# A change to a kernel

A Trainium2 kernel in raw Bass. Each change is traced through the code before it is run; then its result is given, and at the end why.

## The inputs

From the reference program:

~~~python
D_MODEL = 1024
BATCH = 1
SEQ = 256
DEPTH = 1
GRID_W = 64
CTX_LEN = 256
N_MOD = 6
EPS = 1e-6
F_GROUPS = 8
F_GROUP_DIM = 128
F_WIDTH = F_GROUPS * F_GROUP_DIM
D_INNER = 2 * D_MODEL
HEAD_DIM = 64
N_HEADS = D_INNER // HEAD_DIM
N_GROUPS = 4
HEADS_PER_GROUP = N_HEADS // N_GROUPS
D_STATE = 128
BC_WIDTH = N_GROUPS * D_STATE
CONV_K = 5
CHUNK = 128
N_EXPERTS = 32
TOP_K = 4
D_FF = D_MODEL
SWIGLU_LIMIT = 7.0
SWIGLU_ALPHA = 1.702
MOE_BLOCK = 128
OFF_X = 0
OFF_BF = OFF_X + D_INNER
OFF_BB = OFF_BF + BC_WIDTH
OFF_DT = OFF_BB + BC_WIDTH
OFF_CF = OFF_DT + 2 * N_HEADS
OFF_CB = OFF_CF + BC_WIDTH
OFF_Z = OFF_CB + BC_WIDTH
OFF_F = OFF_Z + D_INNER
OFF_GF = OFF_F + F_WIDTH
OFF_GS = OFF_GF + D_MODEL
IN_COLS = OFF_GS + D_MODEL
XB_CH = OFF_DT
CONV_CH = XB_CH + 2 * BC_WIDTH
DEPTH_2 = 2
GROUP = D_MODEL // N_GROUPS
CHUNK_2 = 64
HGRN_HEADS = 4
GLA_HEADS = 4
GLA_KEY = GROUP // (2 * GLA_HEADS)
GLA_GATE_RANK = 16
GLA_GATE_NORM = 16.0
RWKV_HEADS = 4
RWKV_DECAY_RANK = 64
def setup_inputs(seed=0):
    out = dict(first_inputs(seed))
    for name, value in second_inputs(seed + 1).items():
        if name != "x":
            out[name + "_2"] = value
    return out
def setup_inputs(seed=0):
    import zlib
    import numpy as np
    out = dict(_drawn_inputs(seed))
    spreads = {}
    factors = {'ctx': 2.69,
     'c_ctx': 2.869,
     'conv_b': 4.05,
     'ssd_norm_w': 2.67,
     'b_router': 3.187,
     'b_gate_up': 8.0,
     'b_down': 6.454,
     'ln1_g_2': 2.701,
     'ln2_g_2': 3.417,
     'ln2_b_2': 3.505,
     'hgrn_lb_logits_2': 5.695,
     'hgrn_norm_g_2': 22.452,
     'gla_gate_b_2': 7.056,
     'gla_norm_g_2': 23.291,
     'rwkv_w2_2': 7.322,
     'rwkv_a0_2': 6.337,
     'rwkv_k_k_2': 26.453,
     'rwkv_k_a_2': 7.441,
     'rwkv_r_k_2': 5.085,
     'rwkv_lnx_g_2': 22.822,
     'rwkv_lnx_b_2': 31.46,
     'rwkv_v0_2': 8.0,
     'rwkv_v1_2': 3.509,
     'rwkv_v2_2': 3.426}
    for name, (base, spread) in spreads.items():
        noise = np.random.default_rng([zlib.crc32(name.encode()), seed]).standard_normal(out[name].shape)
        drawn = base * np.exp(spread * noise) if base else spread * noise
        out[name] = jnp.asarray(drawn.astype(out[name].dtype))
    for name, factor in factors.items():
        out[name] = (out[name] * factor).astype(out[name].dtype)
    return out
~~~

## The kernel

This version passes the check below. Parts that the changes do not touch are left out, as marked.

~~~python
import concourse.bass as bass
from concourse import mybir
from contextlib import ExitStack
import numpy as np
F32 = mybir.dt.float32
ALU = mybir.AluOpType
ACT = mybir.ActivationFunctionType
D = 1024
KT = D // 128
N = 256
NHEAD = 32
D_IN = 2048
XB = 3072
OFF_DT, OFF_CF, OFF_Z, OFF_F, OFF_GF, OFF_GS = 3072, 3136, 4160, 6208, 7232, 8256
# ... lines 15 to 27 left out
FILL, _at = {}, 0
for _n, _k in FILLS:
# ... lines 30 to 35 stand in the diff
        ("rwkv_k_k_2", 4), ("rwkv_k_a_2", 4), ("rwkv_r_k_2", 4), ("rwkv_lnx_g_2", 4), ("rwkv_lnx_b_2", 4),
        ("rwkv_v0_2", 2), ("mu0", 8), ("mu1", 8), ("mus", 2), ("hgrn_norm_g_2", 2), ("gla_norm_g_2", 2)]
COL, _at = {}, 0
for _n, _k in VECS:
    COL[_n] = _at
    _at += _k
NTAB = (_at + 127) // 128
# ... lines 43 to 79 left out
def vector_rows(a):
    def rows(ap):
# ... lines 82 to 85 left out
    def add(at, ap, lo=0):
# ... lines 87 to 98 left out
        elif name in ("hgrn_norm_g_2", "gla_norm_g_2"):
# ... lines 100 to 104 left out
class Visit:
# ... lines 106 to 109 left out
    def unit(self, j):
        n = self.base * 9 + 2 + 9 * self.s + j
        return n % 6, (n // 6 + 1) * 32 if self.i is None else self.i * 96 + (n // 6 + 1) * 32
# ... lines 113 to 125 left out
def build(nc, a, out, where1, where2):
    ctx = ExitStack()
    with ctx:
# ... lines 129 to 131 left out
        def S(name):
            if name not in sems:
                sems[name] = ctx.enter_context(nc.semaphore(name))
            return sems[name]
        P = [ctx.enter_context(nc.psum_tensor(f"P{i}", [128, 512], F32)) for i in range(8)]
# ... lines 137 to 144 left out
        def k1(n):
            at, w = where1[n]
            return C1[:, at:at + w]
        def reg(at, *dims):
            v = R[:, at:at + int(np.prod(dims))]
            if len(dims) == 2:
                v = v.rearrange("p (a b) -> p a b", a=dims[0])
            if len(dims) == 3:
                v = v.rearrange("p (a b c) -> p a b c", a=dims[0], b=dims[1])
            return v
        hT = reg(0, KT, 2 * N)
        XT = reg(4096, 4, D_IN)
        BT = reg(12288, 4, 1024)
# ... lines 158 to 164 stand in the diff
        csil = reg(SCR + 2064, 2, 512)
        xload = reg(12288, 4, D)
        vload = reg(20480, NTAB, 128)
        modR = reg(24576, 2, 512)
        A1 = reg(SCR, 1024)
        EX = reg(SCR + 1024, 1024)
# ... lines 171 to 181 left out
        dtb = sb("dtb", [128, 64])
        n1s = sb("n1s", [128, 2 * KT])
# ... lines 184 to 197 stand in the diff
        sqb = reg(0, KT, N)
        WX = reg(2048, 6, 2048)
# ... lines 200 to 333 left out
        def proj(ap, c0, w):
            return [(w4(ap, 0, 512, c0, c0 + w), 4, w), (w4(ap, 512, 1024, c0, c0 + w), 4, w)]
        def down(ap, kt, n):
            out = [(w4(ap, 128 * kt, 128 * (kt + min(2, n)), 0, D), min(2, n), D)]
            if n > 2:
                out.append((w4(ap, 128 * (kt + 2), 128 * (kt + n), 0, D), n - 2, D))
            return out
        w_in = a["w_in"][0]
        xb_units = [proj(w_in, c0, 512) for c0 in (*range(0, XB, 512), OFF_CF, OFF_CF + 512)]
# ... lines 343 to 353 stand in the diff
            t0, t1 = CHUNKS2[c]
            return TILES2[t0][0], TILES2[t1 - 1][0] + TILES2[t1 - 1][1] - TILES2[t0][0]
# ... lines 356 to 363 stand in the diff
                     (f"gate{l}", 1), (f"vt{l}", 2), (f"gnA{l}", 1), (f"gnB{l}", 1), (f"sd{l}", 3),
                     (f"rot{l}", 2), (f"rv{l}", 1), (f"rs{l}", 4), (f"ro{l}", 1), (f"rnA{l}", 1), (f"rnB{l}", 1),
                     (f"out{l}", 4), (f"laA{l}", 1), (f"laB{l}", 1)]
            if l:
                jobs += [("rt1", 2), ("ht1", 4), ("rkn1", 1), ("xm", 8)]
            jobs += [(f"lbA{l}", 1), (f"lbB{l}", 1)]
        jobs += [("fin", 8)]
        START, at = {}, 0
        for name, k in jobs:
            START[name] = at
            at += k
# ... lines 375 to 380 stand in the diff
        def a_units(e):
            g, d = one_expert(a["w_gate_up"], e), one_expert(a["w_down"], e)
            return [proj(g, 512 * i, 512) for i in range(4)] + [down(d, 4 * i, 4) for i in range(2)]
# ... lines 384 to 388 left out
        def dense_halves(e):
# ... lines 390 to 392 left out
            for c0 in range(0, off, 256):
                w = min(256, off - c0)
# ... lines 395 to 401 stand in the diff
        def scalar(name, l):
            first = [x for x in ACTS if x not in ("lb_sig", "vm_sig")]
            return len(first) + ACTS.index(name) + 1 if l else first.index(name) + 1
        def mixed(name, l):
            return len(STEPS) * l + STEPS.index(name) + 1
# ... lines 407 to 451 left out
        def wait(eng, name, value):
            if not isinstance(value, int) or value > 0:
                eng.wait_ge(S(name), value)
        @block.sync
        def _(sp):
            cu = Count()
            def load(unit):
                slot = cu.n % 3
                if cu.n >= 3:
                    sp.wait_ge(S("unit_used"), cu.value(cu.n - 2))
# ... lines 462 to 470 left out
            def m_sweep(p):
                v0 = Visit(8 * p, None, 0)
                wait(sp, "m_pe", 88 * p)
                if p == 0:
                    sp.wait_ge(S("unit_used"), max(n for n in range(cu.n) if n % 3 == 0) + 1)
                m_load(v0, -2, 0, 0)
                if p == 0:
                    sp.wait_ge(S("unit_used"), max(n for n in range(cu.n) if n % 3 == 1) + 1)
                m_load(v0, -1, 1, 0)
                for x in visits8(sp, p):
                    e, first = x.expert(), x.i is None and x.s == 0
                    if first and p == 0:
                        sp.wait_ge(S("unit_used"), max(n for n in range(cu.n) if n % 3 == 2) + 1)
# ... lines 484 to 486 left out
                    if first and p == 0:
                        sp.wait_ge(S("mm_free"), START["out1"] + 4)
# ... lines 489 to 519 left out
            def a_sweep(p):
                v0 = Visit(NEXP * p, None, 0)
                wait(sp, "a_pool", v0.at(18, 0))
                if p == 0:
                    sp.wait_ge(S("unit_used"), cu.n - 2)
# ... lines 525 to 527 left out
                if p == 0:
                    sp.wait_ge(S("unit_used"), cu.n - 1)
                a_load(0, 1)
                if p == 0:
                    sp.wait_ge(S("unit_used"), cu.n)
# ... lines 533 to 578 left out
            sp.wait_ge(S("mm_free"), at)
# ... lines 580 to 582 left out
        def _(pe):
            cu, tick, ffc = Count(), Count(), Count()
            ident = k1("ident")
            def mm(out, lhsT, rhs, start=True, stop=True):
                return nc.tensor.matmul(out, lhsT, rhs, start=start, stop=stop, skip_group_check=True)
            def turn(out, in_):
                return nc.tensor.transpose(out, in_, ident[0:in_.shape[0], 0:in_.shape[0]])
            def unit():
                n = cu.n
                cu.n += 1
                extra = 0 if cu.i is None else cu.i * (cu.per // 3 * 32)
                pe.wait_ge(S(f"w_loaded{n % 3}"), extra + 32 * (n // 3 + 1))
                return n
            def wproj(n, w, k, c0, c1):
                return WS[:, 2 * (n % 3) + k // 4, (k % 4) * w + c0:(k % 4) * w + c1]
            def wdown(n, k, m):
                return WS[:, 2 * (n % 3) + k // 2, (k % 2) * D + 128 * m:(k % 2) * D + 128 * m + 128]
            def job(stage, i):
                n = START[stage] + i
                assert n == tick.n, (stage, i, n, tick.n)
# ... lines 603 to 609 stand in the diff
                return psum(stage, n)
# ... lines 611 to 615 left out
            def done(last):
                last.then_inc(S("mm_done"), 1)
            def unit_used():
                pe.wait_ge(S("mm_done"), tick.n)
                pe.sem_inc(S("unit_used"), 1)
            def empty_all():
                pe.wait_ge(S("mm_free"), tick.n)
# ... lines 623 to 628 left out
            def eight(stage, rhs):
                for u in range(2):
                    n = unit()
                    for j in range(4):
                        b = job(stage, 4 * u + j)
                        done(columns(b[:, 0:N], n, 512, 128 * j, 128 * j + 128, rhs))
                    unit_used()
# ... lines 636 to 640 left out
            def slices(stage, src, each):
# ... lines 642 to 644 left out
                pe.wait_ge(S("mm_free"), n - 3)
# ... lines 646 to 649 left out
            def squared(stage, src, n):
                slices(stage, src, lambda k: pe.wait_ge(S("squares"), KT * n + k + 1))
            pe.wait_ge(S("consts"), 16)
            pe.wait_ge(S("xin"), 32)
# ... lines 654 to 661 left out
            def mod_unit(u):
# ... lines 663 to 668 left out
                last.then_inc(S("unit_used"), 1)
# ... lines 670 to 694 left out
            def turn_tile(j):
                pe.wait_ge(S("conv_out"), j + 1)
                if j >= 2:
                    pe.wait_ge(S("turn_free"), j - 1)
# ... lines 699 to 701 left out
            for j in range(32):
# ... lines 703 to 714 left out
                done(last)
# ... lines 716 to 718 left out
                    turn_mod(3 + j // 4)
# ... lines 720 to 725 stand in the diff
            for c in range(4):
                for k in range(KT):
                    last = mm(b[:, 64 * c:64 * c + 64], hT[:, k, 128 * c:128 * c + 128], wproj(n, 64, k, 0, 64),
# ... lines 729 to 734 stand in the diff
                for q, (f, r) in enumerate((("TU", "TL"), ("SL", "SU"), ("ones", "ones"))):
# ... lines 736 to 741 stand in the diff
                d, step, c, g = SSD[i]
                tk = slice(128 * (c - 2), 128 * (c - 2) + 128)
                pe.wait_ge(S("A1_ready"), nx + 1)
                if nx:
                    pe.wait_ge(S("CB_ready"), nx)
                    pe.wait_ge(S("EX_ready"), nx)
                mm(P[4][:, 0:128], Bf[:, 4 * d + g, tk], Cf[:, 4 * d + g, tk])
                for h in range(8):
                    last = mm(P[5 + h // 4][:, 128 * (h % 4):128 * (h % 4) + 128], A1[:, 128 * h:128 * h + 128],
                              k1("TL" if d else "TU"))
                last.then_inc(S("seg_done"), 1)
# ... lines 753 to 773 stand in the diff
                        pe.wait_ge(S("dg_used"), nx)
                    for h in range(8):
# ... lines 776 to 803 stand in the diff
                        last = mm(acc(m), wdown(n, k, m), YT[:, 4 * u + k, :],
                                  u == 0 and k == 0 and m % 2 == 0, u == 3 and k == 3)
# ... lines 806 to 828 stand in the diff
            def router(i, ne, src):
                pe.wait_ge(S("router"), ROUTW[i])
                for c in range(2):
                    b = job(f"rt{i}", c)
# ... lines 833 to 1048 left out
                        pe.sem_inc(S("unit_used"), 1)
# ... lines 1050 to 1081 left out
                        pe.sem_inc(S("unit_used"), 1)
# ... lines 1083 to 1087 left out
                        pe.sem_inc(S("unit_used"), 1)
            def flat(x):
                return x.rearrange("p a b -> p (a b)")
            for l in range(2):
# ... lines 1092 to 1134 left out
                for i in range(8):
                    b = job(f"lm{l}", i)
                    h, q = i // 2, i % 2
                    hp, t, tk = slice(64 * (h % 2), 64 * (h % 2) + 64), h // 2, slice(128 * q, 128 * q + 128)
# ... lines 1139 to 1164 left out
                for c in range(4):
                    q, o = c // 2, slice(64 * (c % 2), 64 * (c % 2) + 64)
                    tk, n = slice(64 * c, 64 * c + 64), 4 * l + c
                    pe.wait_ge(S("S_ready"), 5 * l + c + 1)
                    fresh = True
                    for r in range(2):
                        for h in range(4):
                            hp, t, hv = slice(64 * (h % 2), 64 * (h % 2) + 64), h // 2, slice(64 * h, 64 * h + 64)
# ... lines 1173 to 1184 left out
                    for h in range(4):
                        hv = slice(64 * h, 64 * h + 64)
# ... lines 1187 to 1191 left out
                    for r in range(2):
                        for h in range(4):
                            hp, t, hv = slice(64 * (h % 2), 64 * (h % 2) + 64), h // 2, slice(64 * h, 64 * h + 64)
# ... lines 1195 to 1259 left out
                for h in range(8):
                    hp, hv = slice(64 * (h % 2), 64 * (h % 2) + 64), slice(64 * h, 64 * h + 64)
# ... lines 1262 to 1272 left out
                wo = [unit(), unit()]
# ... lines 1274 to 1294 left out
                for h in range(4):
                    hp, hv = slice(64 * (h % 2), 64 * (h % 2) + 64), slice(64 * h, 64 * h + 64)
# ... lines 1297 to 1346 left out
            def mark(ins, name):
                c = counts.setdefault(name, Count())
                c.n += 1
                ins.then_inc(S(name), 1)
                eng.wait_ge(S(name), c.value(c.n))
# ... lines 1352 to 1356 left out
        def _(dve):
# ... lines 1358 to 1362 left out
            def F(n, ins):
                ins.then_inc(S("mm_free"), 1)
                dve.wait_ge(S("mm_free"), n + 1)
            def ready(stage, i=0):
                n = START[stage] + i
                dve.wait_ge(S("mm_done"), n + 1)
                return n, psum(stage, n)
            def tt(out, a_, b_, op=ALU.mult):
                return v.tensor_tensor(out=out, in0=a_, in1=b_, op=op)
# ... lines 1372 to 1395 left out
            def mod_row(u):
                dve.wait_ge(S("unit_used"), u + 1 if u < 4 else 2 * u - 2)
# ... lines 1398 to 1420 left out
            for j in range(32 + 2):
                if j % 4 == 0 and j > 0:
                    mod_row(3 + j // 4)
                if j < 32:
                    sl = slice(0, 2) if j < 24 else slice(1, 2)
                    dve.wait_ge(S("mm_free"), START["xb"] + j + 1)
# ... lines 1427 to 1450 left out
                    mark(v.tensor_copy(dst, P[4 + i % 2][:, :].rearrange("p (c n) -> p c n", c=4)), "turn_free")
            mod_table(4, 12)
            dve.wait_ge(S("rows"), 48)
# ... lines 1454 to 1462 left out
            dve.wait_ge(S("mm_free"), START["seg"] + 4)
# ... lines 1464 to 1470 stand in the diff
                    dve.wait_ge(S("seg_done"), nx + 1)
                    mark(tt(CBm, P[4][:, 0:128], k1("TL" if d else "TU")), "CB_ready")
                    dve.wait_ge(S("EX_ready"), nx + 1)
                    if nx:
                        dve.wait_ge(S("dg_done"), nx)
                    mark(tt(MT.rearrange("p (h l) -> p h l", h=8), EX.rearrange("p (h l) -> p h l", h=8), over(8, CBm)),
                         "MT_ready")
                    dve.wait_ge(S("yo_done"), nx + 1)
                    mark(tt(YO.rearrange("p (h e) -> p h e", h=8), P[0][:, :].rearrange("p (h e) -> p h e", h=8),
                            ea[:, c, hs].unsqueeze(2).to_broadcast([128, 8, 64])), "yo_used")
                    V(tt(yg, yg, YO, ALU.add))
# ... lines 1482 to 1505 stand in the diff
            for i in range(8):
# ... lines 1507 to 1531 stand in the diff
                    mark(ins, "mix_step")
            for m in range(8):
                n, b = ready("wo", m)
# ... lines 1535 to 1613 left out
            def a_sweep(p):
                def step(ins, name, value):
# ... lines 1616 to 1629 left out
                if p == 0:
                    for name in ("a_u64f", "a_u32f", "a_t64c", "a_y64f", "a_y32f"):
                        dve.sem_inc(S(name), 1)
                    dve.wait_ge(S("mm_free"), START["xs"] + 16)
# ... lines 1634 to 1754 left out
            for l in range(2):
# ... lines 1756 to 1849 left out
                for lev in range(LEVELS + 1):
                    m = 2 * (LEVELS * l + lev)
                    for s_ in range(2):
                        four = slice(4 * s_, 4 * s_ + 4)
# ... lines 1854 to 2015 left out
        def _(act_):
            mark, note = marker(act_)
            roots = [0]
            def fn(out, in_, f, **kw):
                return nc.scalar.activation(out, in_, f, **kw)
            def A(ins):
                mark(ins, "act")
            def F(n, ins):
                ins.then_inc(S("mm_free"), 1)
                act_.wait_ge(S("mm_free"), n + 1)
            def ready(stage, i=0):
                n = START[stage] + i
                act_.wait_ge(S("mm_done"), n + 1)
                return n, psum(stage, n)
# ... lines 2030 to 2052 left out
            act_.dma_start(xload[:, 0:2, :], a["ctx"][0].rearrange("(c p) d -> p c d", p=128)).then_inc(S("xin"), 16)
            act_.dma_start(xload[:, 2:4, :], a["x"][0].rearrange("(c p) d -> p c d", p=128)).then_inc(S("xin"), 16)
# ... lines 2055 to 2060 left out
            for dst, src in ((dtb[:, :], a["dt_bias"]), (av, a["a_log"])):
                act_.dma_start(dst, src.rearrange("a b c -> a (b c)").to_broadcast([128, 64])).then_inc(S("rows"), 16)
            act_.dma_start(dskip, a["d_skip"].to_broadcast([128, 32])).then_inc(S("rows"), 16)
# ... lines 2064 to 2070 left out
            for j in range(33):
# ... lines 2072 to 2079 left out
                if j >= 1:
                    i = j - 1
                    act_.wait_ge(S("conv_done"), i + 1)
                    if i >= 2:
                        act_.wait_ge(S("turned"), min(i - 1, 24))
# ... lines 2085 to 2124 stand in the diff
            inverse_root(iv)
            shift(h2, h2, 0, lambda k: modT[:, 24 + k, 0:1], "h2_ready")
# ... lines 2127 to 2143 left out
            def a_sweep(p):
                def gate(x, n):
                    act_.wait_ge(S("a_gl64"), x.at(1, n + 1))
                    fn(sg64, gl64, ACT.Sigmoid, scale=1.702).then_inc(S("a_sg64"), 1)
                def gate_low(x, n):
                    act_.wait_ge(S("a_g32"), x.at(1, n + 1))
                    wait(act_, "a_act32", x.at(1, n))
                    fn(gl32[0:64, :], P[1][64:128, :], ACT.Copy).then_inc(S("a_shg"), 1)
                def gate_sig(x, n):
                    act_.wait_ge(S("a_gl32"), x.at(1, n + 1))
                    fn(sg32[0:64, :], gl32[0:64, :], ACT.Sigmoid, scale=1.702).then_inc(S("a_sg32"), 1)
                v0 = Visit(NEXP * p, None, 0)
                if p == 0:
                    act_.sem_inc(S("a_t32c"), 1)
# ... lines 2158 to 2162 left out
                for x in visits(act_, p):
                    act_.wait_ge(S("a_u32"), x.at(1, 1))
                    fn(ul32[0:64, :], P[3][64:128, :], ACT.Copy).then_inc(S("a_shu"), 1)
                    act_.wait_ge(S("a_t32"), x.at(1, 1))
                    fn(aT32, P[5][:, 0:256], ACT.Copy).then_inc(S("a_t32c"), 1)
# ... lines 2168 to 2173 left out
                    fn(ys32[0:64, :], P[7][64:128, :], ACT.Copy).then_inc(S("a_shy"), 1)
            def m_sweep(p):
# ... lines 2176 to 2185 left out
                for x in visits8(act_, p):
# ... lines 2187 to 2205 left out
                    wait(act_, "m_yfree", x.at(1, 0))
# ... lines 2207 to 2221 left out
            def project(l, upto):
                while held[0] < 32 * l + upto:
# ... lines 2224 to 2226 left out
                    fn(PT[0:w, ORDER2[j], :], P[j % 2][0:w, 0:N], ACT.Copy).then_inc(S("p_free"), 1)
# ... lines 2228 to 2231 left out
            for l in range(2):
# ... lines 2233 to 2245 left out
                act_.wait_ge(S("mm_free"), START[f"kkn{l}"] + 1)
# ... lines 2247 to 2261 left out
                        project(l, tiles("tk"))
# ... lines 2263 to 2293 left out
                def decays(i):
                    n, d = SPANS[i], df[i % 2]
                    act_.wait_ge(S("gl_diff"), 8 * l + i)
                    left, right = halves(d, n)
                    A(fn(right, halves(cum, n)[1] if n == 64 else right, ACT.Exp))
                    mark(fn(left, left, ACT.Exp, scale=-1.0), "gl_exp")
# ... lines 2300 to 2335 left out
        def _(pool):
# ... lines 2337 to 2340 left out
            def tt(out, a_, b_, op=ALU.mult):
                return g_.tensor_tensor(out=out, in0=a_, in1=b_, op=op)
            def over(k, x):
                return x.unsqueeze(1).to_broadcast([128, k, x.shape[1]])
# ... lines 2345 to 2354 stand in the diff
                hs = slice(32 * d + 8 * g, 32 * d + 8 * g + 8)
                if nx:
                    pool.wait_ge(S("seg_done"), nx)
                mark(tt(A1.rearrange("p (h l) -> p h l", h=8), dA[:, c, hs].unsqueeze(2).to_broadcast([128, 8, 128]),
                        over(8, k1("SU" if d else "SL"))), "A1_ready")
# ... lines 2360 to 2375 stand in the diff
                    nx += 1
            pool.wait_ge(S("squares"), KT)
# ... lines 2378 to 2382 left out
            pool.wait_ge(S("mm_free"), START["ht0"] + 4)
# ... lines 2384 to 2392 left out
            def a_sweep(p):
                def offset(e):
                    return pool.value_load(offs[0:1, bass.ds(e + 32 * p, 1)], min_val=0, max_val=NEXP * 32)
                def turn(value):
                    wait(pool, "a_pool", value)
                    pool.sem_inc(S("a_pool"), 1)
# ... lines 2399 to 2408 left out
                if p == 0:
                    pool.sem_inc(S("a_yfree"), 1)
                    pool.wait_ge(S("cnt_ready"), 1)
                    pool.wait_ge(S("mm_free"), START["xs"] + 8)
                wait(pool, "a_u32", v0.at(1, 0))
                columns(v0, 0, v0.at(18, 0))
                pool.wait_ge(S("a_brow"), v0.at(16, 16))
                wait(pool, "a_gl32", v0.at(1, 0))
                spread(v0, 0, 1)
                columns(v0, 1, v0.at(18, 10))
                wait(pool, "a_act32", v0.at(1, 0))
                spread(v0, 1, 6)
                if p == 0:
                    pool.wait_ge(S("mm_free"), START["xs"] + 16)
                for x in visits(pool, p):
# ... lines 2424 to 2443 left out
                    pool.sem_inc(S("a_yfree"), 1)
            def m_sweep(p):
# ... lines 2446 to 2451 left out
                if p == 0:
                    pool.wait_ge(S("cnt_ready"), 2)
                    pool.wait_ge(S("mm_free"), START["xm"] + 8)
                v0 = Visit(8 * p, None, 0)
                wait(pool, "m_pe", 88 * p)
                columns(v0, 0)
                columns(v0, 1)
                for x in visits8(pool, p):
# ... lines 2460 to 2472 left out
                    pool.sem_inc(S("m_yfree"), 1)
# ... lines 2474 to 2564 left out
~~~

## The check

Each version is built for the chip and then run in the instruction-level simulator with its race detector on. The run must end, and the outputs must be finite and agree with the reference within bounds. A version can fail by a data race, a semaphore race, a deadlock, NaN or inf, wrong values, a read of memory that it has not written, or a refusal by the build. The simulator fills memory that was never written with NaN and refuses most reads of bytes that still belong to an earlier tile.

## Change 1, to the kernel above

~~~diff
--- before.py
+++ after.py
@@ -30,6 +30,19 @@
     FILL[_n] = (_at, _at + _k)
     _at += _k
 assert _at == 8 * len(ORDER2)
+FRONT = ([("gs", m) for m in range(8)] + [("u", i) for i in range(4)] + [("z", 0), ("z", 1)]
+         + [("f1", f) for f in range(4)] + [("z", 2), ("z", 3)] + [("f1", f) for f in range(4, 8)]
+         + [("z", 4), ("z", 5)] + [("f2", i) for i in range(4)] + [("z", 6), ("z", 7)] + [("gf", m) for m in range(8)])
+FRONT_MM = [(j, k) for j, (kind, _) in enumerate(FRONT) for k in range({"f1": 2, "f2": 4}.get(kind, 8))]
+PARTS1 = ([("dt", 24), ("seg1", 8), ("seg3", 12)]
+          + [((g, q), k) for g, ks in enumerate(([10, 10, 5, 5, 5, 5, 6, 6], [3] * 8, [3] * 8, [3] * 6 + [7, 7]))
+             for q, k in enumerate(ks)]
+          + [("end1", 16), ("end2", 8), ("end3", 56)])
+PART1, _at = {}, 0
+for _n, _k in PARTS1:
+    PART1[_n] = (_at, _at + _k)
+    _at += _k
+assert _at == len(FRONT_MM)
 VECS = [("b_mod", 48), ("norm1_w", 8), ("norm2_w", 8), ("conv_w", 160), ("conv_b", 32),
         ("ssd_norm_w", 16), ("final_norm_w", 8), ("ln1_g_2", 16), ("ln1_b_2", 16), ("ln2_g_2", 16),
         ("ln2_b_2", 16), ("hgrn_lb_logits_2", 4), ("gla_gate_b_2", 2), ("rwkv_w0_2", 4), ("rwkv_a0_2", 4),
@@ -158,7 +171,7 @@
         Bf = reg(16384, 8, N)
         Cf = reg(18432, 8, N)
         Y = reg(20480, 2, D_IN)
-        H = reg(24576, 2, 4, 512)
+        H = reg(24576, 2, 2, 512)
         SCR = 28672
         craw = reg(SCR, 2, 2, 260)
         cacc = reg(SCR + 1040, 2, 512)
@@ -184,14 +197,16 @@
         cs = sb("cs", [128, 2 * KT])
         st = sb("st", [128, 16])
         inv = ea.rearrange("p c h -> p (c h)")[:, 0:512]
-        zs = reg(SCR, 2, 512)
         junk = reg(SCR + 1024, 2048)
-        YT = reg(4096, 16, N)
-        GT = reg(8192, KT, N)
-        MX = reg(10240, KT, N)
-        U = reg(12288, 2, D)
-        V_ = reg(14336, 8, 512)
-        UT = reg(18432, 8, N)
+        zt = reg(SCR, 2, N)
+        zs = [BT[:, :, 512 * i:512 * i + 128] for i in range(2)]
+        YT = reg(12288, 16, N)
+        GS = hT[:, :, 0:N]
+        GF = [Bf[:, t, :] for t in (0, 1, 2, 4, 5, 6)] + [Cf[:, t, :] for t in range(2)]
+        MX = reg(24576, KT, N)
+        U = reg(26624, 2, D)
+        V_ = [XT[:, f % 4, 512 * (f // 4):512 * (f // 4) + 512] for f in range(8)]
+        UT = [XT[:, i, 1024:1536] for i in range(4)]
         SPB = 2048 + 32 * N + 2048 + a["const2"].shape[1]
         B0 = SPB
         h2 = reg(0, KT, N)
@@ -343,11 +358,11 @@
         units1 = ([proj(a["w_mod"][0], 512 * i, 512) for i in range(4)]
                   + [u for i in range(8) for u in (xb_units[i], proj(a["w_mod"][0], 512 * (4 + i), 512))]
                   + [proj(w_in, OFF_DT, 64)]
-                  + [proj(w_in, OFF_Z + 512 * i, 512) for i in range(4)]
-                  + [down(a["w_ssd_out"][0], 4 * i, 4) for i in range(4)]
                   + [proj(w_in, OFF_GS + 512 * i, 512) for i in range(2)]
                   + [proj(w_in, OFF_F + 512 * i, 512) for i in range(2)]
+                  + [proj(w_in, OFF_Z + 512 * i, 512) for i in range(4)]
                   + [proj(w_in, OFF_GF + 512 * i, 512) for i in range(2)]
+                  + [down(a["w_ssd_out"][0], 4 * i, 4) for i in range(4)]
                   + [proj(a["w_four_out"][0], 512 * i, 512) for i in range(2)]
                   + [proj(a["w_o"][0], 512 * i, 512) for i in range(2)])
         def chunk2(l, c):
@@ -356,8 +371,8 @@
         def units2(l):
             return ([proj(a["w_in_2"][l], *chunk2(l, c)) for c in range(8)]
                     + [proj(a["w_out_2"][l], 512 * i, 512) for i in range(2)])
-        jobs = [("xin", 8), ("ss1", 1), ("tab", (NTAB + 3) // 4), ("xb", 32), ("dt", 1), ("seg", 4), ("z", 8),
-                ("ytr", 8), ("gs", 8), ("u", 4), ("ff1", 8), ("ff2", 4), ("gf", 8), ("four", 8), ("wo", 8),
+        jobs = [("xin", 8), ("ss1", 1), ("tab", (NTAB + 3) // 4), ("xb", 32), ("dt", 1), ("seg", 4),
+                ("ytr", 8), ("four", 8), ("wo", 8),
                 ("ss2", 1), ("rt0", 2), ("ht0", 4), ("wT0", 1), ("rkn0", 1), ("xs", 16), ("ss3", 1)]
         for l in range(2):
             jobs += [(f"lr{l}", 3), (f"kkn{l}", 1), (f"vmA{l}", l), (f"vmB{l}", l), (f"tk{l}", 3), (f"lm{l}", 8), (f"rkv{l}", 1),
@@ -375,6 +390,8 @@
         PAIRED = {f"{x}{l}" for l in range(2)
                   for x in ("lr", "kkn", "vmA", "vmB", "tk", "lm", "rkv", "gate", "vt", "gnA", "gnB", "sd", "rot")}
         def psum(stage, n):
+            if stage in ("dt", "seg"):
+                return P[n % 2]
             return P[2 + n % 2] if stage in PAIRED else P[n % 4]
         def one_expert(ap, e):
             return ap[0][bass.ds(e, 1)].rearrange("a b c -> (a b) c")
@@ -395,7 +412,8 @@
                 us.append([(a[k][0][:, cols][:, c0:c0 + w].rearrange("(k p) c -> p k c", p=128), KT, w)
                            for k in ("ffn_w_gate_2", "ffn_w_up_2")])
             return us + [down(a["ffn_w_down_2"][0][cols, :], k, n) for k, n in ((0, 4), (4, 4), (8, 3))]
-        SSD = [(d, step, ((0, 1, 2, 3), (1, 0, 3, 2))[d][step], g) for d in range(2) for step in range(4) for g in range(4)]
+        SSD = [(d, step, ((0, 1, 2, 3), (1, 0, 3, 2))[d][step], g) for g in range(4) for step in range(4) for d in range(2)]
+        STATES = [(d, step, g) for d, step, c, g in SSD if step < 3]
         STEPS = ["ang_ready", "rw_shift", "wa_ready", "kk_sq", "v_shift", "cum", "cum_prev", "vm", "abk_ready", "rkr_ready",
                  "inv_end", "o_ready", "o_sq", "qk_ready", "hsq", "gla_ready", "rc_sq", "mix_ready"]
         ACTS = ["lb_sig", "tanh_ready", "wa_sig", "cum_exp", "prev_exp", "vm_sig", "sin_ready", "hsig", "f_log", "hg_sig"]
@@ -603,7 +621,7 @@
                 tick.n += 1
                 if i == 0 and n:
                     pe.wait_ge(S("mm_free"), n)
-                elif stage in PAIRED:
+                elif stage in PAIRED or stage == "seg":
                     pe.wait_ge(S("mm_free"), n - 1)
                 elif n >= 4:
                     pe.wait_ge(S("mm_free"), n - 3)
@@ -720,6 +738,42 @@
                 if j % 4 == 3:
                     unit_used()
                     mod_unit(4 + j // 4)
+            fu = [0]
+            def front(name):
+                for q in range(*PART1[name]):
+                    j, k = FRONT_MM[q]
+                    kind, i = FRONT[j]
+                    if k == 0:
+                        if kind in ("gs", "gf") and i % 4 == 0 or kind in ("u", "z") and i % 2 == 0:
+                            fu[0] = unit()
+                        if j >= 2:
+                            pe.wait_ge(S("f_free"), j - 1)
+                    if k == 1 and j and (FRONT[j - 1][0] in ("gs", "gf") and FRONT[j - 1][1] % 4 == 3
+                                         or FRONT[j - 1][0] in ("u", "z") and FRONT[j - 1][1] % 2 == 1):
+                        pe.wait_ge(S("f_done"), j)
+                        pe.sem_inc(S("unit_used"), 1)
+                    b = P[2 + j % 2]
+                    if kind in ("gs", "gf"):
+                        last = mm(b[:, 0:N], wproj(fu[0], 512, k, 128 * (i % 4), 128 * (i % 4) + 128), hT[:, k, N:2 * N],
+                                  k == 0, k == 7)
+                        end = k == 7
+                    elif kind in ("u", "z"):
+                        c = N + 128 * (i % 2)
+                        last = mm(b[:, :], hT[:, k, c:c + 128], wproj(fu[0], 512, k, 0, 512), k == 0, k == 7)
+                        end = k == 7
+                    elif kind == "f1":
+                        last = mm(b[:, :], U[:, k, 128 * i:128 * i + 128], k1("dft")[:, 512 * k:512 * k + 512], k == 0, k == 1)
+                        end = k == 1
+                    else:
+                        h, t = k // 2, k % 2
+                        last = mm(b[:, 256 * h:256 * h + 256], k1(("dfc", "dfs")[t]), V_[2 * i + h][:, 256 * t:256 * t + 256],
+                                  t == 0, t == 1)
+                        end = k == 3
+                    if end:
+                        last.then_inc(S("f_done"), 1)
+                    if q == len(FRONT_MM) - 1:
+                        pe.wait_ge(S("f_done"), len(FRONT))
+                        pe.sem_inc(S("unit_used"), 1)
             n = unit()
             turn_mod(11)
             b = job("dt", 0)
@@ -729,6 +783,7 @@
                               k == 0, k == KT - 1)
             done(last)
             unit_used()
+            front("dt")
             pe.wait_ge(S("dA_ready"), 1)
             for c in range(4):
                 b = job("seg", c)
@@ -736,6 +791,8 @@
                     mm(b[:, 64 * q:64 * q + 32], k1(f), dA[:, c, 0:32])
                     last = mm(b[:, 64 * q + 32:64 * q + 64], k1(r), dA[:, c, 32:64])
                 done(last)
+                if c % 2:
+                    front(f"seg{c}")
             empty_all()
             nx = ns = 0
             def decays(i, nx):
@@ -753,21 +810,20 @@
             for i, (d, step, c, g) in enumerate(SSD):
                 if step >= 2:
                     tk = slice(128 * (c - 2), 128 * (c - 2) + 128)
-                    if SSD[i - 1][1] < 2:
-                        decays(i, nx)
-                    pe.wait_ge(S("H_ready"), 12 * d + 4 * (step - 1) + g + 1)
+                    pe.wait_ge(S("H_ready"), STATES.index((d, step - 1, g)) + 1)
                     if nx:
                         pe.wait_ge(S("yo_used"), nx)
-                    mm(P[0][:, :], Cf[:, 4 * d + g, tk], H[:, d, g, :]).then_inc(S("yo_done"), 1)
+                    mm(P[0][:, :], Cf[:, 4 * d + g, tk], H[:, g % 2, d, :]).then_inc(S("yo_done"), 1)
                 if step < 3:
                     pe.wait_ge(S("XW_ready"), ns + 1)
                     if ns:
                         pe.wait_ge(S("H_ready"), ns)
                     mm(P[1][:, :], BT[:, c, 512 * d + 128 * g:512 * d + 128 * g + 128], XW).then_inc(S("st_done"), 1)
                     ns += 1
+                if i + 1 < len(SSD) and SSD[i + 1][1] >= 2:
+                    decays(i + 1, nx + 1 if step >= 2 else nx)
+                front((g, i % 8))
                 if step >= 2:
-                    if i + 1 < len(SSD) and SSD[i + 1][1] >= 2:
-                        decays(i + 1, nx + 1)
                     pe.wait_ge(S("XD_ready"), nx + 1)
                     pe.wait_ge(S("MT_ready"), nx + 1)
                     if nx:
@@ -776,28 +832,21 @@
                         last = mm(P[7][:, 64 * h:64 * h + 64], MT[:, 128 * h:128 * h + 128], XD[:, 64 * h:64 * h + 64])
                     last.then_inc(S("dg_done"), 1)
                     nx += 1
-            def tokens_wide(stage, units):
-                for u in range(units):
-                    n = unit()
-                    for c in range(2):
-                        b = job(stage, 2 * u + c)
-                        for k in range(KT):
-                            last = mm(b[:, :], hT[:, k, N + 128 * c:N + 128 * c + 128], wproj(n, 512, k, 0, 512),
-                                      k == 0, k == KT - 1)
+            for name in ("end1", "end2", "end3"):
+                front(name)
+            pe.wait_ge(S("dg_used"), nx)
+            pe.wait_ge(S("f_free"), len(FRONT))
+            pe.wait_ge(S("mix_step"), 1)
+            for u in range(4):
+                if u < 2:
+                    for i in range(4 * u, 4 * u + 4):
+                        b = job("ytr", i)
+                        for tt in range(2):
+                            for c in range(2):
+                                last = turn(b[:, 256 * tt + 128 * c:256 * tt + 128 * c + 128],
+                                            Y[:, c, 256 * i + 128 * tt:256 * i + 128 * tt + 128])
                         done(last)
-                    unit_used()
-            pe.wait_ge(S("dg_used"), nx)
-            tokens_wide("z", 4)
-            pe.wait_ge(S("mix_step"), 1)
-            for i in range(8):
-                b = job("ytr", i)
-                for tt in range(2):
-                    for c in range(2):
-                        last = turn(b[:, 256 * tt + 128 * c:256 * tt + 128 * c + 128],
-                                    Y[:, c, 256 * i + 128 * tt:256 * i + 128 * tt + 128])
-                done(last)
-            empty_all()
-            for u in range(4):
+                pe.wait_ge(S("mm_free"), START["ytr"] + 2 * (u + 1))
                 n = unit()
                 for k in range(4):
                     for m in range(8):
@@ -806,23 +855,7 @@
                 last.then_inc(S("unit_used"), 1)
             pe.wait_ge(S("unit_used"), cu.n)
             pe.sem_inc(S("acc_done"), 1)
-            eight("gs", lambda k: hT[:, k, N:2 * N])
-            tokens_wide("u", 2)
-            empty_all()
-            for f in range(8):
-                b = job("ff1", f)
-                for c in range(2):
-                    last = mm(b[:, :], U[:, c, 128 * f:128 * f + 128], k1("dft")[:, 512 * c:512 * c + 512], c == 0, c == 1)
-                done(last)
-            empty_all()
-            for i in range(4):
-                b = job("ff2", i)
-                for q in range(2):
-                    mm(b[:, 256 * q:256 * q + 256], k1("dfc"), V_[:, 2 * i + q, 0:256], True, False)
-                    last = mm(b[:, 256 * q:256 * q + 256], k1("dfs"), V_[:, 2 * i + q, 256:512], False, True)
-                done(last)
-            eight("gf", lambda k: hT[:, k, N:2 * N])
-            eight("four", lambda k: UT[:, k, :])
+            eight("four", lambda k: UT[k // 2][:, N * (k % 2):N * (k % 2) + N])
             pe.wait_ge(S("mix_step"), 3)
             eight("wo", lambda k: MX[:, k, :])
             squared("ss2", sc1, 0)
@@ -1464,7 +1497,15 @@
             mark(tt(wst, dtt, ea[:, :, 64:128]), "wst_ready")
             nx = ns = 0
             dve.wait_ge(S("Y_init"), 2)
-            for d, step, c, g in SSD:
+            def gate_y(i):
+                g, c, j = i // 2, i % 2, FRONT.index(("z", i))
+                b, four = P[2 + j % 2][:, :].rearrange("p (q n) -> p q n", q=4), zs[i % 2]
+                dve.wait_ge(S("z_sig"), i + 1)
+                tt(four, four, b).then_inc(S("f_free"), 1)
+                dve.wait_ge(S("f_free"), j + 1)
+                yc = Y[:, c, 512 * g:512 * g + 512].rearrange("p (q n) -> p q n", q=4)
+                mark(tt(yc, yc, four), "z_used")
+            for i, (d, step, c, g) in enumerate(SSD):
                 hs = slice(32 * d + 8 * g, 32 * d + 8 * g + 8)
                 yg = Y[:, c - 2, 512 * g:512 * g + 512] if step >= 2 else None
                 if step >= 2:
@@ -1482,24 +1523,21 @@
                 if step < 3:
                     dve.wait_ge(S("st_done"), ns + 1)
                     if step == 0:
-                        mark(v.tensor_copy(H[:, d, g, :], P[1][:, :]), "H_ready")
+                        mark(v.tensor_copy(H[:, g % 2, d, :], P[1][:, :]), "H_ready")
                     else:
-                        hv = H[:, d, g, :].rearrange("p (h e) -> p h e", h=8)
+                        hv = H[:, g % 2, d, :].rearrange("p (h e) -> p h e", h=8)
                         V(tt(hv, hv, ea[:, c, 128 + 32 * d + 8 * g:128 + 32 * d + 8 * g + 8].unsqueeze(2)
                              .to_broadcast([128, 8, 64])))
-                        mark(tt(H[:, d, g, :], H[:, d, g, :], P[1][:, :], ALU.add), "H_ready")
+                        mark(tt(H[:, g % 2, d, :], H[:, g % 2, d, :], P[1][:, :], ALU.add), "H_ready")
                     ns += 1
                 if step >= 2:
                     dve.wait_ge(S("dg_done"), nx + 1)
                     mark(tt(yg, yg, P[7][:, :], ALU.add), "dg_used")
                     nx += 1
-            for i in range(8):
-                n, b = ready("z", i)
-                u, c = i // 2, i % 2
-                dve.wait_ge(S("z_sig"), i + 1)
-                F(n, tt(zs[:, i % 2, :], zs[:, i % 2, :], b[:, :]))
-                yc = Y[:, c, 512 * u:512 * u + 512]
-                mark(tt(yc, yc, zs[:, i % 2, :]), "z_used")
+                if g and i % 8 in (3, 6):
+                    gate_y(2 * (g - 1) + (i % 8 == 6))
+            gate_y(6)
+            gate_y(7)
             rooted()
             V(ts(Y[:, 0, :], Y[:, 0, :], st[:, 0:1], None, ALU.mult, ALU.bypass))
             mark(ts(Y[:, 1, :], Y[:, 1, :], st[:, 1:2], None, ALU.mult, ALU.bypass), "mix_step")
@@ -1507,25 +1545,17 @@
                 n, b = ready("ytr", i)
                 V(ts(YT[:, 2 * i, :], b[:, 0:N], col("ssd_norm_w", 2 * i), None, ALU.mult, ALU.bypass))
                 F(n, ts(YT[:, 2 * i + 1, :], b[:, N:2 * N], col("ssd_norm_w", 2 * i + 1), None, ALU.mult, ALU.bypass))
-            dve.wait_ge(S("mm_free"), START["gs"] + 8)
             dve.wait_ge(S("acc_done"), 1)
             for i in range(4):
-                ins = tt(MX[:, 2 * i:2 * i + 2, :], P[4 + i][:, :].rearrange("p (t n) -> p t n", t=2), GT[:, 2 * i:2 * i + 2, :])
+                ins = tt(MX[:, 2 * i:2 * i + 2, :], P[4 + i][:, :].rearrange("p (t n) -> p t n", t=2), GS[:, 2 * i:2 * i + 2, :])
                 if i < 3:
                     V(ins)
                 else:
                     mark(ins, "mix_step")
-            for f in range(8):
-                n, b = ready("ff1", f)
-                F(n, v.tensor_copy(V_[:, f, :], b[:, :]))
-            for i in range(4):
-                n, b = ready("ff2", i)
-                F(n, v.tensor_copy(UT[:, 2 * i:2 * i + 2, :], b[:, :].rearrange("p (t n) -> p t n", t=2)))
-            dve.wait_ge(S("mm_free"), START["gf"] + 8)
             for m in range(8):
                 n, b = ready("four", m)
-                F(n, tt(zs[:, m % 2, 0:N], b[:, 0:N], GT[:, m, :]))
-                ins = tt(MX[:, m, :], MX[:, m, :], zs[:, m % 2, 0:N], ALU.add)
+                F(n, tt(zt[:, m % 2, :], b[:, 0:N], GF[m]))
+                ins = tt(MX[:, m, :], MX[:, m, :], zt[:, m % 2, :], ALU.add)
                 if m < 7:
                     V(ins)
                 else:
@@ -2085,40 +2115,60 @@
                         act_.wait_ge(S("conv_out"), i - 1)
                     s = slice(0, 2 * N) if i < 24 else slice(N, 2 * N)
                     mark(fn(csil[:, i % 2, s], cacc[:, i % 2, s], ACT.Sigmoid), "conv_sig")
+            fj = [0]
+            def front(name):
+                q = PART1[name][1]
+                while fj[0] < len(FRONT) and (q == len(FRONT_MM) or FRONT_MM[q][0] > fj[0]):
+                    j = fj[0]
+                    kind, i = FRONT[j]
+                    b = P[2 + j % 2]
+                    fj[0] += 1
+                    act_.wait_ge(S("f_done"), j + 1)
+                    if kind == "z":
+                        if i >= 2:
+                            act_.wait_ge(S("z_used"), i - 1)
+                        mark(fn(zs[i % 2], b[:, :].rearrange("p (q n) -> p q n", q=4), ACT.Sigmoid), "z_sig")
+                        continue
+                    wait(act_, "f_free", j)
+                    if kind == "gs":
+                        ins = fn(GS[:, i, :], b[:, 0:N], ACT.Sigmoid)
+                    elif kind == "gf":
+                        ins = fn(GF[i], b[:, 0:N], ACT.Sigmoid)
+                    elif kind == "u":
+                        ins = fn(U[:, i % 2, 512 * (i // 2):512 * (i // 2) + 512], b[:, :], ACT.Copy)
+                    else:
+                        ins = fn((V_ if kind == "f1" else UT)[i], b[:, :], ACT.Copy)
+                    ins.then_inc(S("f_free"), 1)
+                    act_.wait_ge(S("f_free"), j + 1)
             act_.wait_ge(S("abs"), 1)
             mark(fn(dA, dA, ACT.Exp, scale=-1.0), "exp_neg")
             A(fn(av, av, ACT.Exp))
             act_.wait_ge(S("one_more"), 1)
             mark(fn(dA, dA, ACT.Ln), "ln")
+            front("dt")
             for c in range(4):
                 n, b = ready("seg", c)
                 F(n, fn(ea[:, c, :], b[:, 0:192], ACT.Exp))
-            for nx in range(16):
-                act_.wait_ge(S("seg_done"), nx + 1)
-                if nx:
-                    act_.wait_ge(S("MT_ready"), nx)
-                A(fn(EX[:, 0:512], P[5][:, :], ACT.Exp))
-                mark(fn(EX[:, 512:1024], P[6][:, :], ACT.Exp), "EX_ready")
-            for i in range(8):
-                n, b = ready("z", i)
-                if i >= 2:
-                    act_.wait_ge(S("z_used"), i - 1)
-                mark(fn(zs[:, i % 2, :], b[:, :], ACT.Sigmoid), "z_sig")
+                if c % 2:
+                    front(f"seg{c}")
+            nx = 0
+            for i, (d, step, c, g) in enumerate(SSD):
+                if i + 1 < len(SSD) and SSD[i + 1][1] >= 2:
+                    act_.wait_ge(S("seg_done"), nx + 1)
+                    if nx:
+                        act_.wait_ge(S("MT_ready"), nx)
+                    A(fn(EX[:, 0:512], P[5][:, :], ACT.Exp))
+                    mark(fn(EX[:, 512:1024], P[6][:, :], ACT.Exp), "EX_ready")
+                    nx += 1
+                front((g, i % 8))
+            front("end1")
+            front("end2")
             act_.wait_ge(S("z_used"), 8)
             for c in range(2):
                 A(fn(junk, Y[:, c, :], ACT.Square, accum_out=st[:, c:c + 1]))
             A(fn(st[:, 0:2], st[:, 0:2], ACT.Ln, scale=1.0 / D_IN, bias=eps(0)))
             inverse_root(st[:, 0:2])
-            for m in range(8):
-                n, b = ready("gs", m)
-                F(n, fn(GT[:, m, :], b[:, 0:N], ACT.Sigmoid))
-            for i in range(4):
-                n, b = ready("u", i)
-                F(n, fn(U[:, i % 2, 512 * (i // 2):512 * (i // 2) + 512], b[:, :], ACT.Copy))
-            act_.wait_ge(S("mix_step"), 2)
-            for m in range(8):
-                n, b = ready("gf", m)
-                F(n, fn(GT[:, m, :], b[:, 0:N], ACT.Sigmoid))
+            front("end3")
             iv = inv[:, 0:N]
             square(sc1, xT, 0, "mm_free", lambda k: START["wo"] + k + 1)
             log_of("ss2", 0, iv, N, 1.0 / D, 0)
@@ -2345,10 +2395,12 @@
             def heads(x):
                 return x.unsqueeze(2).to_broadcast([128, 8, 64])
             mark(g_.memset(craw, 0.0), "pool_set")
-            pool.wait_ge(S("wst_ready"), 1)
+            pool.wait_ge(S("rows"), 48)
+            pool.wait_ge(S("turn_free"), 16)
             for c in range(2):
                 mark(tt(Y[:, c, :].rearrange("p (h e) -> p h e", h=32), XT[:, 2 + c, :].rearrange("p (h e) -> p h e", h=32),
                         dskip.unsqueeze(2).to_broadcast([128, 32, 64])), "Y_init")
+            pool.wait_ge(S("wst_ready"), 1)
             nx = ns = 0
             def steps(i, nx):
                 d, step, c, g = SSD[i]
@@ -2360,16 +2412,14 @@
             for i, (d, step, c, g) in enumerate(SSD):
                 hs = slice(32 * d + 8 * g, 32 * d + 8 * g + 8)
                 xg = XT[:, c, 512 * g:512 * g + 512].rearrange("p (h e) -> p h e", h=8)
-                if step >= 2 and SSD[i - 1][1] < 2:
-                    steps(i, nx)
                 if step < 3:
                     if ns:
                         pool.wait_ge(S("st_done"), ns)
                     mark(tt(XW.rearrange("p (h e) -> p h e", h=8), xg, heads(wst[:, c, hs])), "XW_ready")
                     ns += 1
+                if i + 1 < len(SSD) and SSD[i + 1][1] >= 2:
+                    steps(i + 1, nx + 1 if step >= 2 else nx)
                 if step >= 2:
-                    if i + 1 < len(SSD) and SSD[i + 1][1] >= 2:
-                        steps(i + 1, nx + 1)
                     if nx:
                         pool.wait_ge(S("dg_done"), nx)
                     mark(tt(XD.rearrange("p (h e) -> p h e", h=8), xg, heads(dtt[:, c, hs])), "XD_ready")
~~~

### Trace

1. The hunks, in order.
 - FRONT (40 blocks), FRONT_MM (one entry per matmul) and PARTS1/PART1 cut the front matmuls into named parts.
 - H shrinks to [2, 2, 512], indexed by g % 2.
 - zs moves into BT, YT over BT, GS into hT[:, :, 0:N], GF into Bf/Cf, MX over H's old range, U to 26624, and V_ and UT into XT.
 - The unit order becomes gs, u, z, gf, down.
 - Jobs z, gs, u, ff1, ff2, gf are dropped. dt/seg use P[n % 2].
 - SSD becomes g outer, step, d inner. STATES is new.
 - PE gains front(name) on P[2 + j % 2] with f_done/f_free. The SSD loop is reordered and the ytr/down tail interleaved.
 - DVE gains gate_y. ACT gains front and a merged EX loop. Pool moves Y_init earlier and reorders steps/XW.

2. Does the part table cover the matmuls? FRONT_MM holds gs 64, u 32, z 64, f1 16, f2 16, gf 64 = 256. PARTS1 holds 24+8+12 = 44, group 0 52 (96), group 1 24 (120), group 2 24 (144), group 3 32 (176), then 16+8+56 (256). The assert holds. Block numbers are gs 0-7, u 8-11, z0 = 12, z1 = 13, f1 0-3 = 14-17, z2 = 18, z3 = 19, f1 4-7 = 20-23, z4, z5 = 24, 25, f2 = 26-29, z6, z7 = 30, 31, gf = 32-39.

3. Buffers. H is 24576..26624 and U 26624..28672, so they are disjoint. MX shares H's range, but is first written after `acc_done`, past the last H read. GS overwrites the context half of hT, which the dt job read. dt ends with `unit_used()`, whose wait on mm_done precedes front("dt"), and ACT writes GS only after f_done. zs[0] is BT columns 0:128 and zs[1] is 512:640, both of group 0, and z0 starts in group 1. The f_done increment sits on a later matmul, and the Trainium skill's TensorE page says matmuls complete in program order, so group 0's BT reads are over. These close.

4. Units. FRONT takes two for gs (i % 4 == 0), two for u, four for z and two for gf, in the order of units1. Releases come at k == 1 of blocks 4, 8, 10, 12, 14, 20, 26, 32, 36 and at the last entry: ten for ten. Closed.

5. Banks. dt and seg sit on P[0]/P[1], front on P[2]/P[3]. The dt job has i == 0, so it waits `mm_free` n and every earlier job bank is empty. seg waits n - 1 after its first job, which has i == 0 too and waits n: right for two banks. `empty_all()` precedes the SSD use of P[0]/P[1]. Banks used by turn_mod are in lines left out.

6. Is f_free, incremented by ACT and DVE, ordered? ACT runs `wait(act_, "f_free", j)` before a non-z block and waits j + 1 after it. DVE's gate_y comes after z_sig, which follows ACT's wait for the preceding non-z block, and gate_y waits j + 1 itself. The increments are in sequence.

7. First trips. In front("dt") (entries 0-23, blocks 0-2) block 2 needs `f_free` 1. ACT reaches front("dt") after `ln`, which needs only dt's result through DVE, so it arrives. In group 0 PE issues decays(i + 1) before front, so ACT gets its seg_done, does EX, then consumes blocks. Part (0,7) ends at 96, where FRONT_MM[96][0] = 12, so ACT has freed blocks 0-11 and f_free is 12.

8. Middle trip: group 1, parts of three entries. (1,0) = 96-98, (1,1) = 99-101, (1,2) = 102-104, (1,3) = 105-107, (1,4) = 108-110, (1,5) = 111-113, (1,6) = 114-116. z0 is 96-103, z1 is 104-111, block 14 is 112-113, block 15 is 114-115. z0 ends in (1,2). ACT's part end 105 gives FRONT_MM[105][0] = 13 > 12, so it writes z_sig 1. DVE's gate_y(0) runs at the end of i % 8 == 3 and brings f_free to 13. PE's block 14, k == 0 (entry 112, in (1,5)) needs `f_free` 13: met.

9. Who brings f_free to 14? Block 13 is z1, so only gate_y(1) does. DVE calls it by `if g and i % 8 in (3, 6): gate_y(2 * (g - 1) + (i % 8 == 6))`, which is 1 at g = 1, i % 8 == 6. That line stands after `dve.wait_ge(S("dg_done"), nx + 1)` of the same iteration (i % 8 == 6 is step 3, d = 0).

10. PE at i % 8 == 6 of group 1 runs the P[0] matmul, no state matmul (step 3), decays for i % 8 == 7, then `front((g, i % 8))`, and only afterwards the P[7] matmuls with `last.then_inc(S("dg_done"), 1)`. front((1,6)) begins at entry 114: j = 15, k = 0, hence `pe.wait_ge(S("f_free"), j - 1)` = 14. PE therefore waits for gate_y(1) before it can issue the dg_done increment that DVE needs to reach gate_y(1).

11. Can ACT break the cycle? At i % 8 == 5 it writes EX for the next step, then front((1,5)) ends at 114 where FRONT_MM[114][0] = 15, so it handles blocks 13 and 14. Block 13 gives z_sig 2. Block 14 is f1 and stops at `wait(act_, "f_free", 14)`, the same value. It cannot supply that increment, since f_free is then 13.

12. Could another increment make dg_done large enough? Each P[7] set increments it once, after its own front, and DVE asks exactly nx + 1. Group 1, i % 8 == 6 has nx = 6 (four in group 0, two in group 1), so DVE wants 7 and PE has given 6. Pool then stands at i % 8 == 7, where XD also wants dg_done 7. No engine moves.

13. Is PE blocked earlier for another reason? At i % 8 == 6 its waits are H_ready for (0, 2, 1), yo_used 6, A1_ready, CB_ready 7 and EX_ready 7. DVE issues CBm before its dg_done wait, ACT wrote EX at i % 8 == 5, and Pool wrote A1 before XD. All are met, so PE arrives at the f_free wait.

14. Remaining places. Group 2 uses blocks 18-23 with the same placement of z3's gate. Pool's earlier Y_init waits for `rows` 48 and `turn_free` 16. dskip is the third 16-count DMA on rows. The order of the turned tiles is in lines left out.

15. Weighing. The cycle PE (f_free 14) to DVE (gate_y(1) behind dg_done 7) to PE (dg_done behind front((1,6))) holds on every schedule, because it rests on program order and exact counts. The accesses traced before it are ordered. The forecast is a hang in group 1 of the SSD loop.

Verdict before the run: it deadlocks (chance of passing: 3 in 100).

### Result

The version deadlocked.

~~~text
DeadlockException: Deadlock detected!
simulate(): machine quiescent with 20 timeline(s) still parked — deadlock:
  Core 0: PE waits for ACT, ACT waits for DVE, DVE waits for PE.
  The program has branches, so an instruction said to be still to come may never run.
  Core 0: PE is stuck at I-3180 (Matmult, kernel.py:605): f_free (Sem137) is 13 and must be >= 14. ACT I-21479 (Activation, kernel.py:2050) would add 1, but ACT is stuck at it; 26 more instructions would add to it.
  Core 0: ACT is stuck at I-21479 (Activation, kernel.py:2050): f_free (Sem137) is 13 and must be >= 14. DVE I-16367 (TensorTensor, kernel.py:1404) would add 1, but comes 2 instructions after I-16364, where DVE is stuck; 26 more instructions would add to it.
  Core 0: DVE is stuck at I-16364 (TensorTensor, kernel.py:1404): dg_done (Sem149) is 6 and must be >= 7. PE I-3194 (Matmult, kernel.py:605) would add 1, 
~~~

## Trying a fix

Steps 9 to 11 found this: the message's PE and ACT at `f_free` 13 of 14, and DVE at `dg_done` 6 of 7, are `front((1,6))`, block 14 and `gate_y(1)`. Groups 2 and 3 repeat it; gating at `i % 8 == 5` mends all three.

~~~diff
--- before.py
+++ after.py
@@ -1535,6 +1535,6 @@
                     mark(tt(yg, yg, P[7][:, :], ALU.add), "dg_used")
                     nx += 1
-                if g and i % 8 in (3, 6):
-                    gate_y(2 * (g - 1) + (i % 8 == 6))
+                if g and i % 8 in (3, 5):
+                    gate_y(2 * (g - 1) + (i % 8 == 5))
             gate_y(6)
             gate_y(7)
~~~

The odd z blocks 13, 19 and 25 end inside parts (1,5), (2,5) and (3,5), whose f blocks need only the even gate's count. PE can therefore issue that step's `dg_done`, and ACT, having written EX, supplies `z_sig`. The odd gate then precedes part 6. The counts close through `end3`; the remaining risk is the moved buffers in the tail, which the run never reached, and their users in left-out lines. Chance of passing: 77 in 100.

The patched version passed the check.

The run confirms that gating z1, z3 and z5 one step earlier lets the loop and the tail end with right outputs; the patched version was not run on a chip. The patch cures the fault: each odd gate now waits for a `dg_done` that PE issues without that gate. No front block is moved or dropped. The changed lines serve groups 1 to 3 alike, and `gate_y(6)` and `gate_y(7)` stand after the loop.

## Why change 1 failed

The rule that decides this comes from the code: an increment must not sit behind a wait that needs the waiter's own later work. A front part placed before the P[7] matmuls may therefore ask only for gates that DVE reaches without that step's `dg_done`. Before the change, the z stage followed the SSD loop on PE and DVE, so no such cycle existed. The cycle rests on the kernel's own semaphore waits, so a chip would hang too (not run).

The trace in hindsight. The forecast of a hang was right. Steps 9 and 10 decided it, and steps 11 and 12 ruled out ACT and an extra `dg_done`. Steps 5 and 14 left the banks of `turn_mod` and the order of the turned tiles to lines left out; the pass of the patched version shows no checker fault there. Step 14 only noted group 2's placement; counting its entries gives the same cycle at block 21, and group 3's at block 27, neither of which the patched version has.

To carry over. When blocks of one engine's work are interleaved into a loop by a count table, find for each block's free-wait which engine gives that increment and what loop wait stands before it. Then check that the waiting engine issues its part of that loop wait earlier than the block.
